# A change to a kernel

A Trainium2 kernel in raw Bass. Each change is traced through the code before it is run; then its result is given, and at the end why.

## The inputs

From the reference program:

~~~python
D_MODEL = 1024
BATCH = 1
SEQ = 512
DEPTH = 2
CHUNK = 64
Q_BLOCK = 128
HEAD_DIM = 64
A_HEADS = 4
A_V_DIM = 2 * HEAD_DIM
B_HEADS = 8
B_KV_HEADS = 2
B_GROUP = B_HEADS // B_KV_HEADS
WINDOW = 128
W_CHUNKS = WINDOW // CHUNK
BAND = (W_CHUNKS + 1) * CHUNK
C_HEADS = 8
IDX_HEADS = 4
IDX_DIM = 32
TOPK_MAX = 256
NUM_BUCKETS = 32
MAX_DISTANCE = 1024
REL_HEADS = A_HEADS + B_HEADS + C_HEADS
N_BRANCH = 3
BRANCH_WIDTH = 512
N_GROUPS = 4
EXPERTS_PER_GROUP = 4
N_EXPERTS = N_GROUPS * EXPERTS_PER_GROUP
TOP_E = 2
EXPERT_FF = 256
EPS = 1e-6
NEG = -1e30
COL_SIZES = (A_HEADS * 2 * HEAD_DIM, A_HEADS * 2 * HEAD_DIM, A_HEADS * A_V_DIM,
             B_HEADS * HEAD_DIM, B_KV_HEADS * HEAD_DIM, B_KV_HEADS * HEAD_DIM,
             C_HEADS * HEAD_DIM, HEAD_DIM, HEAD_DIM,
             IDX_HEADS * IDX_DIM, IDX_DIM, IDX_HEADS)
IN_COLS = sum(COL_SIZES)
kernel_name = 'hybrid_chunk_causal_block'
_drawn_inputs = setup_inputs
def setup_inputs(seed: int = 0) -> dict:
    key = jax.random.key(seed)
    ks = jax.random.split(key, 20)
    def nrm(k, shape, scale):
        return jax.random.normal(k, shape, jnp.float32) * scale
    return {
        'x': nrm(ks[0], (BATCH, SEQ, D_MODEL), 1.0),
        'rel_bias': nrm(ks[1], (NUM_BUCKETS, REL_HEADS), 0.5),
        'norm_mix_g': 1.0 + nrm(ks[2], (DEPTH, D_MODEL), 0.05),
        'w_in': nrm(ks[3], (DEPTH, D_MODEL, IN_COLS), D_MODEL ** -0.5),
        'qk_norm_g': 1.0 + nrm(ks[4], (DEPTH, N_BRANCH, 2, HEAD_DIM), 0.05),
        'diff_lambda': nrm(ks[5], (DEPTH, 4, HEAD_DIM), 0.1),
        'diff_subln_g': 1.0 + nrm(ks[6], (DEPTH, A_V_DIM), 0.05),
        'sinks': nrm(ks[7], (DEPTH, B_HEADS), 0.5),
        'w_branch': nrm(ks[8], (DEPTH, N_BRANCH, BRANCH_WIDTH, D_MODEL), BRANCH_WIDTH ** -0.5),
        'w_gate': nrm(ks[9], (DEPTH, D_MODEL, N_BRANCH * D_MODEL), D_MODEL ** -0.5),
        'b_gate': nrm(ks[10], (DEPTH, N_BRANCH * D_MODEL), 0.02),
        'w_out': nrm(ks[11], (DEPTH, D_MODEL, D_MODEL), D_MODEL ** -0.5),
        'norm_ffn_g': 1.0 + nrm(ks[12], (DEPTH, D_MODEL), 0.05),
        'w_router_group': nrm(ks[13], (DEPTH, D_MODEL, N_GROUPS), D_MODEL ** -0.5),
        'b_router_group': nrm(ks[14], (DEPTH, N_GROUPS), 0.01),
        'w_router_expert': nrm(ks[15], (DEPTH, D_MODEL, N_EXPERTS), D_MODEL ** -0.5),
        'b_router_expert': nrm(ks[16], (DEPTH, N_EXPERTS), 0.01),
        'w_ff_gate': nrm(ks[17], (DEPTH, N_EXPERTS, D_MODEL, EXPERT_FF), D_MODEL ** -0.5),
        'w_ff_up': nrm(ks[18], (DEPTH, N_EXPERTS, D_MODEL, EXPERT_FF), D_MODEL ** -0.5),
        'w_ff_down': nrm(ks[19], (DEPTH, N_EXPERTS, EXPERT_FF, D_MODEL), EXPERT_FF ** -0.5),
    }
def setup_inputs(seed=0):
    import zlib
    import numpy as np
    out = dict(_drawn_inputs(seed))
    spreads = {}
    factors = {'sinks': 8.0, 'b_gate': 2.763, 'b_router_group': 3.116, 'b_router_expert': 3.148}
    for name, (base, spread) in spreads.items():
        noise = np.random.default_rng([zlib.crc32(name.encode()), seed]).standard_normal(out[name].shape)
        drawn = base * np.exp(spread * noise) if base else spread * noise
        out[name] = __import__('jax').numpy.asarray(drawn.astype(out[name].dtype))
    for name, factor in factors.items():
        out[name] = (out[name] * factor).astype(out[name].dtype)
    return out
~~~

## The kernel

This version passes the check below. Parts that the changes do not touch are left out, as marked.

~~~python
import itertools
import math
from contextlib import ExitStack
import numpy as np
import concourse.bass as bass
from concourse import mybir
F32 = mybir.dt.float32
F32R = mybir.dt.float32r
I32 = mybir.dt.int32
ALU = mybir.AluOpType
ACT = mybir.ActivationFunctionType
AX = mybir.AxisListType
P = 128
D_MODEL, SEQ, DEPTH = 1024, 512, 2
CHUNK, HD = 64, 64
A_HEADS, B_HEADS, B_KV, C_HEADS = 4, 8, 2, 8
# ... lines 17 to 20 left out
N_BRANCH, WIDTH = 3, 512
N_GROUPS, PER_GROUP = 4, 4
# ... lines 23 to 28 left out
TT = SEQ // P
KT = D_MODEL // P
RAW_SLOTS = 3
UNIT_KT = 2
SPAN = 640
CAPACITY = P
# ... lines 35 to 45 left out
EXPERT_AT = [PER_GROUP * (e % N_GROUPS) + e // N_GROUPS for e in range(N_EXPERTS)]
# ... lines 47 to 52 left out
class Job:
    def __init__(self, g):
# ... lines 55 to 59 left out
        else:
# ... lines 61 to 63 left out
            first = A_HEADS + 2 * self.pair
# ... lines 65 to 123 left out
def hybrid_block(nc, x, rel_bias, norm_mix_g, w_in, qk_norm_g, diff_lambda, diff_subln_g, sinks, w_branch,
# ... lines 125 to 139 left out
    def sem(name):
        return ctx.enter_context(nc.semaphore(name))
    with ctx:
# ... lines 143 to 162 left out
        xn = mixed[:, :, :].rearrange("p (t a) n -> p t (a n)", a=2)
        chunk_rows = (ptmp[:, :, :], mixed[:, 0:TT, :])
        ytmp = sb("ytmp", [P, SEQ])
# ... lines 166 to 176 left out
        ident = sb("ident", [P, P])
# ... lines 178 to 212 left out
        pick = score[:, 464:592].rearrange("p (k t e) -> p k t e", k=2, t=TT)
        both = hT_hi[:, 4, 0:64].rearrange("p (t e) -> p t e", t=TT)
        pick_token = hT_hi[:, 4, 64:192].rearrange("p (k t e) -> p k t e", k=2, t=TT)
        best, second, latest = (score[:, n:n + 5 * TT].rearrange("p (t g) -> p t g", t=TT) for n in (592, 612, 632))
        prod = score[:, 656:784].rearrange("p (k t e) -> p k t e", k=2, t=TT)
# ... lines 218 to 225 left out
        rank = sb("rank", [P, 2, TT])
# ... lines 227 to 240 left out
        slot_weight = sb("slot_weight", [P, N_EXPERTS])
        over_weight = sb("over_weight", [P, 8])
        pick_weight = score[:, 848:976].rearrange("p (k t e) -> p k t e", k=2, t=TT)
        mix_gain = probs[:, 2:4, :].rearrange("p a n -> p (a n)")
        gather_rows = probs[:, :, :].rearrange("p (b a) n -> p b (a n)", b=2)
# ... lines 246 to 251 stand in the diff
        def down_rows(e):
            return work[:, (PIECES * e + 2) % RING].rearrange("p (k c) n -> p k (c n)", k=2)
        banks = [ctx.enter_context(nc.psum_tensor(f"bank{i}", [P, 512], F32)) for i in range(8)]
        G = banks[0:4]
        S = banks[4:6]
# ... lines 257 to 262 stand in the diff
        toep = nc.dram_tensor("toeplitz_dram", (REL_HEADS, SPAN), F32, kind="Internal").ap()
        stair = nc.dram_tensor("staircase_dram", (REL_HEADS, P * (SPAN + 1)), F32, kind="Internal").ap()
        xn_dram = nc.dram_tensor("normed_dram", (SEQ, D_MODEL), F32, kind="Internal").ap()
        pre_i = sem("pre_i")
        pre_c = sem("pre_c")
        pre_b = sem("pre_b")
# ... lines 269 to 271 left out
        stair_in = sem("stair_in")
# ... lines 273 to 282 left out
        raw_in = [sem(f"raw_in{i}") for i in range(RAW_SLOTS)]
        split_hi = sem("split_hi")
        split_done = sem("split_done")
        unit_used = sem("unit_used")
        par_turned = sem("par_turned")
        gain_spread = sem("gain_spread")
# ... lines 289 to 294 stand in the diff
        gains_ready = sem("gains_ready")
        ss_act = sem("ss_act")
        ss_dve = sem("ss_dve")
        ms_done = sem("ms_done")
        rs_done = sem("rs_done")
        xn_done = sem("xn_done")
# ... lines 301 to 327 left out
        pair_in = [sem("pair_in0"), sem("pair_in1")]
# ... lines 329 to 347 left out
        slots_in = sem("slots_in")
        slots_counted = sem("slots_counted")
        slots_known = sem("slots_known")
        piece_in = [sem(f"piece_in{i}") for i in range(RING)]
        first_half = sem("first_half")
        gathered = [[sem(f"gathered{i}_{l}") for i in range(2)] for l in range(DEPTH)]
        et_turned = sem("et_turned")
        et_act = sem("et_act")
        et_dve = sem("et_dve")
        gu_done = sem("gu_done")
        silu_done = sem("silu_done")
        hid_done = sem("hid_done")
        hid_turned = sem("hid_turned")
        hidT_hi = sem("hidT_hi")
        hidT_done = sem("hidT_done")
        down_hi = sem("down_hi")
# ... lines 364 to 370 left out
        w_counted = sem("w_counted")
        w_known = sem("w_known")
        early_sems = [par, row_par, gain_in, gain_spread, gain_ready, hi_by_act, *raw_in, split_hi, split_done, unit_used, par_turned, pcol_ready,
                      lam_summed, lam_exped, gains_ready, ss_act, ss_dve, ms_done, rs_done, xn_done, nt_done,
                      nhi_done, nlo_done, g_done, g_free, chunk_copied, squared, reduced, cms_done, crs_done,
# ... lines 376 to 385 stand in the diff
        e_known = sem("e_known")
        e_got = [sem(f"e_got_{l}") for l in range(DEPTH)]
        e_turned = sem("e_turned")
        e_et = sem("e_et")
        e_gu = sem("e_gu")
# ... lines 391 to 407 left out
        def unit_source(unit, l):
            kind = unit[0]
            if kind == "in":
                _, c0, w = P_CHUNKS[unit[1]]
                src, u = layer_of(w_in, l)[:, :, c0:c0 + w], unit[2]
            elif kind == "gate":
                _, n, c, u = unit
                c0 = n * D_MODEL + c * 512
                src = layer_of(w_gate, l)[:, :, c0:c0 + 512]
            elif kind == "y":
                _, n, c, u = unit
                src = w_branch.rearrange("l n w d -> (l n) w d")[l * N_BRANCH + n:l * N_BRANCH + n + 1, :, c * 512:c * 512 + 512]
            else:
                _, c, u = unit
                src = layer_of(w_out, l)[:, :, c * 512:c * 512 + 512]
            src = src[:, u * UNIT_KT * P:(u + 1) * UNIT_KT * P, :]
# ... lines 424 to 432 left out
        def _(sp):
            def constants():
                for r in (0, 20):
                    sp.dma_start(part_sum[r:r + 20, :], identity[0:20, 0:20]).then_inc(pre_c, 16)
                for dst, src in ((o_rows[:, 1, 0, :], before), (eids[:, :], expert_ids), (tokens[:, :], token_ids)):
                    sp.dma_start(dst, src).then_inc(pre_c, 16)
# ... lines 439 to 442 left out
            def parameters(l):
# ... lines 444 to 459 left out
                sp.dma_start(sink_row[:, :], layer_of(sinks, l).broadcast_to([P, B_HEADS])).then_inc(row_par, 16)
                sp.dma_start(lconst[:, :], layer_of(layer_consts, l).broadcast_to([P, 2])).then_inc(row_par, 16)
                sp.dma_start(br[:, 0:4], layer_of(b_router_group, l).broadcast_to([P, 4])).then_inc(row_par, 16)
                sp.dma_start(br[:, 4:20], layer_of(b_router_expert, l).broadcast_to([P, 16])).then_inc(row_par, 16)
# ... lines 464 to 469 left out
            def bias_rows(l, gh, dst, done):
                if l == 0:
                    sp.wait_ge(stair_in, 16 * (gh + 1))
# ... lines 473 to 501 left out
            sp.dma_start(ident[:, :], identity).then_inc(pre_i, 16)
# ... lines 503 to 512 left out
            for l in range(DEPTH):
                for n in range(RAW_SLOTS, len(units)):
# ... lines 515 to 531 left out
                    if 0 <= h < REL_HEADS and l == 0:
# ... lines 533 to 536 left out
                        if h:
                            sp.wait_ge(stair_in, 16 * h)
                        sp.dma_start(steps, copies).then_inc(stair_in, 16)
                for n in range(PIECES * N_EXPERTS):
# ... lines 541 to 551 left out
                    if part < 2:
                        for half, w in enumerate((w_ff_gate, w_ff_up)):
                            src = layer_of(w, l)[:, EXPERT_AT[e], part * 512:(part + 1) * 512, :]
                            sp.dma_start(work[:, slot, :, half * FF:(half + 1) * FF],
                                         src.rearrange("a (k p) n -> p (a k) n", p=P)).then_inc(piece_in[slot], 16)
# ... lines 557 to 567 left out
                def over_weights(i):
                    e = sp.value_load(over_expert[0:1, i:i + 1], min_val=0, max_val=N_EXPERTS - 1)
                    le = l * N_EXPERTS + e
                    for part in range(PIECES):
# ... lines 572 to 579 left out
                        if part < 2:
                            for half, w in enumerate((w_ff_gate, w_ff_up)):
                                src = w.rearrange("l e d f -> (l e) d f")[bass.ds(le, 1), part * 512:(part + 1) * 512, :]
                                sp.dma_start(work[:, slot, :, half * FF:(half + 1) * FF],
                                             src.rearrange("a (k p) n -> p (a k) n", p=P)).then_inc(piece_in[slot], 16)
                        else:
                            src = w_ff_down.rearrange("l e f d -> (l e) f d")[bass.ds(le, 1)]
                            sp.dma_start(work[:, slot].rearrange("p (k c) n -> p k (c n)", k=2),
                                         src.rearrange("a (k p) n -> p (a k) n", p=P)).then_inc(piece_in[slot], 16)
                over_blocks(sp, over_weights)
                if l < DEPTH - 1:
                    sp.wait_ge(et_turned, 2 * N_EXPERTS)
# ... lines 592 to 716 left out
        def _(pe):
# ... lines 718 to 751 left out
            def router_parts(a, first, end):
# ... lines 753 to 757 left out
                for q in range(4):
                    kt = 4 * a + q
# ... lines 760 to 768 left out
            def keep_warm(n):
                for _ in range(n):
                    nc.tensor.matmul(T[0][:, :], hT_hi[:, 0, 0:P], hT_hi[:, 0, :], start=True, stop=True)
            def out_tail(first_unit):
                def unit_tile(u, t):
                    n = first_unit + u
                    pe.wait_ge(split_done, n + 1)
                    for kk in range(UNIT_KT):
                        kt = u * UNIT_KT + kk
# ... lines 778 to 795 left out
            def rows_chunk(k, first_unit, width, lhs_hi, lhs_lo, between=None, n_units=UNITS_K):
                out_banks = banks[4:8] if k == OUT_CHUNK else G
                for u in range(n_units):
# ... lines 799 to 802 left out
                    for t in range(TT):
# ... lines 804 to 807 left out
                        for kk in range(UNIT_KT):
                            kt = u * UNIT_KT + kk
# ... lines 810 to 836 left out
            def index_logits(first):
                if first == 0:
                    pe.wait_ge(t_free, T_BLOCKS["I"])
                else:
                    pe.wait_ge(relu_done, first)
# ... lines 842 to 846 left out
            def dense_step(group):
                kind, n, c, u, t, kk, first, last_of_bank, last_of_unit = group
# ... lines 849 to 857 left out
                kt = u * UNIT_KT + kk
# ... lines 859 to 941 left out
            def turn_gathered(e):
                pe.wait_ge(gathered[l][e % 2], 16 * (e // 2 + 1))
                if e >= 1:
                    pe.wait_ge(et_act, e)
                    pe.wait_ge(et_dve, e)
                for a in range(2):
                    for q in range(4):
                        dt = 4 * a + q
# ... lines 950 to 955 stand in the diff
                    pe.wait_ge(et_dve, e + 1)
                if e >= 2:
                    pe.wait_ge(hid_done, e - 1)
                for part in range(2):
                    n = PIECES * e + part
                    pe.wait_ge(piece_in[n % RING], 32 * (n // RING + 1))
                    for kk in range(4):
# ... lines 963 to 968 stand in the diff
                                                work[:, n % RING, kk, :], start=(kt == 0), stop=(kt == KT - 1))
                    last.then_inc(first_half if part == 0 else gu_done, 1)
            def turn_hidden(e):
                pe.wait_ge(hid_done, e + 1)
                if e >= 2:
                    pe.wait_ge(hidT_done, e - 1)
                for f in range(2):
                    last = nc.tensor.transpose(T[e % 2][:, f * P:(f + 1) * P],
                                               sq[:, e % 2, FF + f * P:FF + (f + 1) * P], ident[:, :])
                last.then_inc(hid_turned, 1)
            def down(e):
                pe.wait_ge(hidT_done, e + 1)
# ... lines 981 to 983 left out
                for c in range(2):
# ... lines 985 to 988 left out
                    for f in range(2):
                        part = slice(f * P, (f + 1) * P)
                        if e == N_EXPERTS - 1:
                            last = nc.tensor.matmul(G[2 + c][:, :], pT[:, e % 2, part],
# ... lines 993 to 995 left out
                        last = three(G[2 + c][:, :], hid_hi[:, e % 2, part], hid_lo[:, e % 2, part], w_hi[:, c, f, :],
# ... lines 997 to 999 left out
            for l in range(DEPTH):
# ... lines 1001 to 1010 left out
                nc.tensor.transpose(G[TT - 1][:, 0:N_ROWS], prow[:, :],
                                    ident[0:N_ROWS, 0:N_ROWS]).then_inc(par_turned, 1)
# ... lines 1013 to 1040 left out
                for t in range(TT):
                    pe.wait_ge(parts_copied, 1 + t // (TT - 1))
                    last = nc.tensor.matmul(G[2][:, 20 * t:20 * t + 20], ytmp[0:40, t * P:(t + 1) * P], part_sum[:, :],
                                            start=True, stop=True)
                last.then_inc(logits_summed, 1)
                keep_warm(18)
                pe.wait_ge(picked, 1)
                every = both[:, :, :].rearrange("p t e -> p (t e)")
                nc.tensor.matmul(S[1][:, 0:TT * N_EXPERTS], upper[:, :], every, start=True, stop=False)
                for t in range(1, TT):
                    last = nc.tensor.matmul(S[1][:, t * N_EXPERTS:TT * N_EXPERTS], ones[:, :],
                                            every[:, 0:(TT - t) * N_EXPERTS], start=False, stop=(t == TT - 1))
                last.then_inc(counted, 1)
                keep_warm(5)
                for k in range(2):
                    pe.wait_ge(onehot_ready, k + 1)
                    for t in range(TT):
# ... lines 1058 to 1066 stand in the diff
                    if e == 0:
                        pe.wait_ge(over_summed, 1)
                        nc.tensor.matmul(T[1][:, 0:N_EXPERTS], ones[:, :].bitcast(F32), tile_sum[:, :], start=True,
                                         stop=True).then_inc(over_counted, 1)
                    if e == 1:
# ... lines 1072 to 1079 left out
                    if e < N_EXPERTS - 1:
                        turn_gathered(e + 1)
# ... lines 1082 to 1096 left out
                    if e == N_EXPERTS - 1:
                        turn_gathered(e + 1)
                def over_block(i):
                    if i == 0:
                        pe.wait_ge(et_act, N_EXPERTS + 1)
                        pe.wait_ge(et_dve, N_EXPERTS + 1)
# ... lines 1103 to 1111 left out
                    for part in range(2):
                        n = PIECES * (N_EXPERTS + i) + part
                        pe.wait_ge(piece_in[n % RING], 32 * (n // RING + 1))
                        for kk in range(4):
                            kt = 4 * part + kk
# ... lines 1117 to 1139 left out
        def _(act):
# ... lines 1141 to 1150 left out
            def norm_hi(t):
                for a in range(2):
                    act.wait_ge(nt_done, 2 * t + a + 1)
                    nc.scalar.activation(hT_hi[:, 4 * a:4 * a + 4, t * P:(t + 1) * P],
                                         banks[4 + 2 * (t % 2) + a][:, :].rearrange("p (q n) -> p q n", q=4),
                                         ACT.Copy).then_inc(nhi_done, 1)
# ... lines 1157 to 1161 left out
            def turned_hi(a, t):
                act.wait_ge(nt_done, KT + 4 * a + t + 1)
                dst = (oT_hi, hT_hi)[a][:, 0:4, t * P:(t + 1) * P]
                nc.scalar.activation(dst, banks[4 + t][:, :].rearrange("p (q n) -> p q n", q=4),
                                     ACT.Copy).then_inc(nhi_done, 1)
# ... lines 1167 to 1169 left out
            def chunk_out(c):
# ... lines 1171 to 1173 left out
                for t in range(TT):
# ... lines 1175 to 1178 left out
                    if name == "Av":
                        nc.scalar.activation(av[:, t, :], ps[:, :], ACT.Copy).then_inc(g_free, 1)
                        continue
                    if name == "I":
# ... lines 1183 to 1187 left out
                        nc.scalar.activation(iw[:, t, :], ps[:, 288:292], ACT.Copy).then_inc(chunk_copied, 1)
                        w = 64
                    elif name == "Bkv":
                        nc.scalar.activation(bv[:, t, :], ps[:, 128:256], ACT.Copy)
                        nc.scalar.activation(rows[:, t, 256:384], ps[:, 0:128], ACT.Copy).then_inc(chunk_copied, 1)
                        w = 128
                    else:
                        nc.scalar.activation(rows[:, t, :], ps[:, :], ACT.Copy).then_inc(chunk_copied, 1)
# ... lines 1196 to 1209 left out
            def turned_out(c):
                name = P_CHUNKS[c][0]
                for b in range(T_BLOCKS[name]):
                    n = fills[0]
                    act.wait_ge(t_done, n + 1)
                    src = turn_banks[b][:, :]
# ... lines 1216 to 1225 left out
                    nc.scalar.activation(dst, src, ACT.Copy, scale=gain).then_inc(t_free, 1)
                    fills[0] += 1
            def index_relu(n):
# ... lines 1229 to 1232 left out
                nc.scalar.activation(probs[:, n % 4, 0:nk], S[n % 2][:, 0:nk], ACT.Relu).then_inc(relu_done, 1)
# ... lines 1234 to 1242 left out
            def copy_turned(job, m):
# ... lines 1244 to 1246 left out
                if job.turns == 1 and job.pair is not None:
                    nc.scalar.activation(pT_bufs[job.g % 2][:, 0:2, 0:job.nk],
                                         T[0][:, 0:2 * job.nk].rearrange("p (m n) -> p m n", m=2),
                                         ACT.Copy).then_inc(t_free, 1)
                    return
                nc.scalar.activation(pT_bufs[job.g % 2][:, m, 0:job.nk], T[0][:, 0:job.nk], ACT.Copy).then_inc(t_free, 1)
            def pair_hi(q, src):
                act.wait_ge(g_done, 4 * (dense_chunk("y", q // 4, 1) + 1))
                nc.scalar.activation(oT_hi[:, q % 4, :], src, ACT.Copy).then_inc(ohi_done, 1)
            def attention():
                for s in range(SLOTS):
# ... lines 1258 to 1271 left out
                    if ended and ended.pair is not None and ended.i == TT - 1:
                        act.wait_ge(pv_done, valued(ended.g))
                        if ended.pair in SPLIT_SLOT:
                            nc.scalar.activation(held[ended.pair // 4][:, ended.u, :], O[:, :],
                                                 ACT.Copy).then_inc(o_free, 1)
# ... lines 1277 to 1279 left out
                    if b is not None:
                        act.wait_ge(t_done, rows_fill[b] + 1)
                        nc.scalar.activation(oT_hi[:, b, :], T[0][:, :], ACT.Copy,
                                             scale=sub_gain[:, 0:1]).then_inc(ohi_done, 1)
                    for kind, n, c, _, t, _, _, last_of_bank, _ in groups_of(s):
                        if kind == "gate" and last_of_bank:
                            act.wait_ge(g_done, 4 * dense_chunk("gate", n, c) + t + 1)
                            if n == 2:
                                act.wait_ge(pv_done, valued(A_JOBS - 1))
                                act.wait_ge(s_done, SCORED[A_JOBS + TT * B_HEADS // 2 - 1])
                            row = ROW_BGATE + n * KT + c * 4 + t
                            nc.scalar.activation(gates[n][c * 4 + t], G[t][:, :], ACT.Tanh, scale=0.5,
                                                 bias=pcol[:, row:row + 1]).then_inc(g_free, 1)
                for dt in range(KT):
# ... lines 1294 to 1304 stand in the diff
                if e == 0:
                    act.wait_ge(et_first, 4)
                    act.sem_inc(et_act, 1)
                else:
                    last.then_inc(et_act, 1)
            def weights_hi(e):
                n = PIECES * e + 2
                act.wait_ge(piece_in[n % RING], 16 * (n // RING + 1))
                for c in range(2):
                    if e:
                        act.wait_ge(down_done, 2 * (e - 1) + c + 1)
                    nc.scalar.activation(w_hi[:, c, :, :], down_rows(e)[:, :, c * 512:(c + 1) * 512],
                                         ACT.Copy).then_inc(down_hi, 1)
            def rows_down(e):
# ... lines 1319 to 1323 left out
                nc.scalar.activation(xn[:, e % 4, 0:512], G[2][:, :], ACT.Copy,
                                     scale=slot_weight[:, EXPERT_AT[e]:EXPERT_AT[e] + 1]).then_inc(y_act, 1)
            def table_rows():
                for a in range(2):
                    act.wait_ge(pre_mm, a + 1)
                    nc.scalar.activation(akT[0:REL_HEADS, a, 0:SPAN // 2], S[a][0:REL_HEADS, 0:SPAN // 2],
                                         ACT.Copy, scale=-1.0).then_inc(pre_row, 1)
            for l in range(DEPTH):
# ... lines 1332 to 1335 left out
                for t in range(3):
                    if t == (0 if l else 1):
                        for a in range(2):
                            act.wait_ge(gain_spread, a + 1)
                            nc.scalar.activation(mix_gain[:, a * 512:(a + 1) * 512], G[a][:, :],
                                                 ACT.Copy).then_inc(gain_ready, 1)
# ... lines 1342 to 1346 left out
                nc.scalar.activation(pcol[:, :], G[TT - 1][:, 0:N_ROWS], ACT.Copy).then_inc(pcol_ready, 1)
# ... lines 1348 to 1358 left out
                nc.scalar.activation(w_hi[:, n % 2, :, :], raw[:, n % RAW_SLOTS, :, :], ACT.Copy).then_inc(hi_by_act, 1)
# ... lines 1360 to 1373 left out
                act.dma_start(slot_id, slot_ids).then_inc(slots_in, 16)
# ... lines 1375 to 1387 left out
                for t in range(TT):
                    nc.scalar.activation(xn[:, t, :], X[:, t, :], ACT.Copy, scale=row_rs[:, 1, t:t + 1]).then_inc(xn_done, 1)
                    act.wait_ge(xn_done, 2 * TT + t + 1)
                    act.dma_start(xn_dram[t * P:(t + 1) * P, :], xn[:, t, :]).then_inc(xn_out, 16)
# ... lines 1392 to 1395 left out
                for e in range(N_EXPERTS + 1):
                    if e < N_EXPERTS:
                        act.wait_ge(gu_done, e + 1)
                        if e >= 2:
                            act.wait_ge(hid_done, e - 1)
                        nc.scalar.activation(sq[:, e % 2, 0:FF], G[e % 2][:, 0:FF], ACT.Silu).then_inc(silu_done, 1)
# ... lines 1402 to 1410 left out
                def over_act(i):
# ... lines 1412 to 1418 left out
                    nc.scalar.activation(sq[:, 0, 0:FF], G[0][:, 0:FF], ACT.Silu).then_inc(e_silu, 1)
# ... lines 1420 to 1428 left out
        def _(v):
            links = [0]
            def link(ins):
                links[0] += 1
                ins.then_inc(dve[l], 1)
                v.wait_ge(dve[l], links[0])
            def norm_scale(t):
                v.wait_ge(rs_done, t + 1)
                for a in range(2):
                    cols = slice(a * 512, (a + 1) * 512)
                    nc.vector.scalar_tensor_tensor(xn[:, t, cols], X[:, t, cols], row_rs[:, 0, t:t + 1],
                                                   mix_gain[:, cols], ALU.mult, ALU.mult).then_inc(xn_done, 1)
# ... lines 1441 to 1448 left out
            def out_rows(t, c):
                v.wait_ge(g_done, 4 * (OUT_CHUNK + c) + t + 1)
                rows = X[:, t, c * 512:(c + 1) * 512]
                src = banks[4 + t] if c == 0 else G[t]
                nc.vector.tensor_tensor(rows, src[:, :], rows, ALU.add).then_inc(g_free, 1)
# ... lines 1454 to 1459 left out
            def mix_out():
# ... lines 1461 to 1471 left out
                nc.vector.tensor_tensor_reduce(ptmp[:, 1, :], X[:, TT - 1, 512:1024], X[:, TT - 1, 512:1024], 1.0, 0.0,
                                               ALU.mult, ALU.add, row_ss[:, 2, TT - 1:TT]).then_inc(ss_dve, 1)
# ... lines 1474 to 1476 left out
                nc.vector.tensor_scalar(row_ms[:, 1, :], row_ss[:, 1, :], 1.0 / D_MODEL, EPS, ALU.mult,
                                        ALU.add).then_inc(ms_done, 1)
# ... lines 1479 to 1482 left out
            def chunk_stats(c):
# ... lines 1484 to 1486 left out
                for t in range(TT):
                    v.wait_ge(squared, n_red[0] + 1)
                    nc.vector.tensor_reduce(ss[:, t, :],
                                            sq[:, n_red[0] % 2, 0:heads * HD].rearrange("p (g d) -> p g d", d=HD),
                                            AX.X, ALU.add).then_inc(reduced, 1)
                    n_red[0] += 1
                v.wait_ge(reduced, n_red[0])
                nc.vector.tensor_scalar(head_ms[:, c % 2, 0:heads * TT], head_ss[:, c % 2, 0:heads * TT],
                                        1.0 / HD, EPS, ALU.mult, ALU.add).then_inc(cms_done, 1)
                n_cms[0] += 1
            def chunk_scale(c):
# ... lines 1498 to 1507 left out
                src = chunk_rows[c % 2]
# ... lines 1509 to 1517 left out
                first = 384 if name == "I" else 256
# ... lines 1519 to 1523 left out
            def index_score(i):
# ... lines 1525 to 1529 left out
                for h in range(IDX_HEADS):
# ... lines 1531 to 1533 left out
                    if h == 0:
                        nc.vector.tensor_scalar(dst, probs[:, n % 4, 0:nk], w, 0.0, ALU.mult,
                                                ALU.add).then_inc(relu_used, 1)
                    else:
                        nc.vector.scalar_tensor_tensor(dst, probs[:, n % 4, 0:nk], w, dst, ALU.mult,
                                                       ALU.add).then_inc(relu_used, 1)
# ... lines 1540 to 1550 left out
            def soft(job):
# ... lines 1552 to 1562 left out
                else:
                    tile_bias = [pair_bias[job.pair % 2][:, m, :] for m in range(2)]
                    if job.i == 0:
                        v.wait_ge(pair_in[job.pair % 2], 64 * (job.pair // 2 + 1))
# ... lines 1567 to 1579 left out
                first = 2 * P * (scored_together(g) and g % 2)
# ... lines 1581 to 1599 left out
            def rows_out(job):
# ... lines 1601 to 1606 left out
                if i == TT - 1:
# ... lines 1608 to 1613 left out
                    nc.vector.tensor_scalar(o_ms[:, b % 2, :], o_ss[:, b % 2, :], 1.0 / P, EPS, ALU.mult,
                                            ALU.add).then_inc(oms_done, 1)
# ... lines 1616 to 1630 left out
            def branch_out(n, c, t):
# ... lines 1632 to 1636 left out
                if n == 0:
                    nc.vector.scalar_tensor_tensor(gate, gate, 1.0, G[t][:, :], ALU.add, ALU.mult).then_inc(g_free, 1)
                    return
                link(nc.vector.scalar_tensor_tensor(G[t][:, :], gate, 1.0, G[t][:, :], ALU.add, ALU.mult))
                if n == 1:
                    nc.vector.tensor_tensor(gates[0][dt], gates[0][dt], G[t][:, :], ALU.add).then_inc(g_free, 1)
                else:
                    nc.vector.tensor_tensor(G[t][:, :], gates[0][dt], G[t][:, :], ALU.add).then_inc(y2_sum, 1)
# ... lines 1645 to 1681 left out
            def first_only(flags, values, least):
# ... lines 1683 to 1687 left out
                link(nc.vector.tensor_tensor(flags, ordered, latest.unsqueeze(3).broadcast_to([P, TT, 5, 4]),
                                             ALU.is_equal))
            def route():
                for n, rows in enumerate((slice(0, 3 * P), slice(3 * P, 4 * P))):
                    v.wait_ge(logits_done, n + 1)
                    nc.vector.tensor_copy(ytmp[0:40, rows], G[n][0:40, rows]).then_inc(parts_copied, 1)
                v.wait_ge(logits_summed, 1)
                raw_logits = G[2][:, 0:20 * TT].rearrange("p (t n) -> p t n", t=TT)
                v.wait_ge(rs_done, TT + 1)
                link(nc.vector.tensor_tensor(logit[:, :, :], raw_logits,
                                             row_rs[:, 1, :].unsqueeze(2).broadcast_to([P, TT, 20]), ALU.mult))
                link(nc.vector.tensor_tensor(logit[:, :, :], logit[:, :, :],
                                             br[:, :].unsqueeze(1).broadcast_to([P, TT, 20]), ALU.add))
# ... lines 1701 to 1703 left out
                link(nc.vector.scalar_tensor_tensor(beaten, is_best, LOWEST, sets, ALU.mult, ALU.add))
                link(nc.vector.tensor_reduce(second, beaten, AX.X, ALU.max))
                first_only(is_second, beaten, second)
                for k, chosen in enumerate((is_best, is_second)):
                    dst = pick[:, k].rearrange("p t (g e) -> p t g e", g=4)
                    last = nc.vector.tensor_tensor(dst, is_best[:, :, 0, :].unsqueeze(3).broadcast_to([P, TT, 4, 4]),
                                                   chosen[:, :, 1:5, :], ALU.mult)
                link(last)
                nc.vector.tensor_tensor(both[:, :, :], pick[:, 0], pick[:, 1], ALU.add).then_inc(picked, 1)
                nc.vector.tensor_tensor(pick_token, pick, tokens[:, :].unsqueeze(1).unsqueeze(3).broadcast_to(
                    [P, 2, TT, N_EXPERTS]), ALU.mult)
                v.wait_ge(counted, 1)
                earlier = S[1][:, 0:TT * N_EXPERTS].rearrange("p (t e) -> p t e", t=TT)
                link(nc.vector.tensor_tensor(prod, pick, earlier.unsqueeze(1).broadcast_to([P, 2, TT, N_EXPERTS]),
                                             ALU.mult))
                link(nc.vector.tensor_reduce(rank[:, :, :], prod, AX.X, ALU.add))
                v.wait_ge(slots_in, 16)
                for k in range(2):
# ... lines 1722 to 1730 stand in the diff
                link(nc.vector.tensor_tensor(four(0), logit[:, :, 0:4],
                                             best[:, :, 0].unsqueeze(2).broadcast_to([P, TT, 4]), ALU.subtract))
                link(nc.vector.memset(rt[:, 1, :], 0.0))
                for n, values in ((14, best), (15, second)):
                    link(nc.vector.tensor_tensor(four(9), is_best[:, :, 0, :], values[:, :, 1:5], ALU.mult))
                    link(nc.vector.tensor_reduce(one(n), four(9), AX.X, ALU.add))
                nc.vector.tensor_tensor(rt[:, 1, 0:TT], one(15), one(14), ALU.subtract).then_inc(rexp_in, 1)
                link(nc.vector.tensor_tensor(prod, pick, eids[:, :].unsqueeze(1).unsqueeze(1).broadcast_to(
                    [P, 2, TT, N_EXPERTS]), ALU.mult))
                link(nc.vector.tensor_reduce(eid[:, :, :], prod, AX.X, ALU.add))
                nc.vector.tensor_reduce(tile_sum[:, :], both[:, :, :].bitcast(F32).rearrange("p t e -> p e t"),
                                        AX.X, ALU.add).then_inc(over_summed, 1)
            def route_over():
                one = lambda n: rt[:, n, 0:TT]
                v.wait_ge(over_counted, 1)
                for m in range(MORE):
                    ids = slice(m * N_EXPERTS, (m + 1) * N_EXPERTS)
                    last = nc.vector.scalar_tensor_tensor(over_ids[:, ids], T[1][:, 0:N_EXPERTS],
                                                          (m + 1) * CAPACITY + 0.5, block_ids[:, ids],
# ... lines 1750 to 1756 left out
                link(nc.vector.scalar_tensor_tensor(more, from_zero, N_EXPERTS - 0.5, past, ALU.is_gt, ALU.add))
                link(nc.vector.scalar_tensor_tensor(expert, more, -float(N_EXPERTS), from_zero, ALU.mult, ALU.add))
                nc.vector.tensor_copy(over_expert[:, :], expert).then_inc(over_known, 1)
                v.wait_ge(rexp_out, 1)
                link(nc.vector.tensor_reduce(one(10), rt[:, 0, :].rearrange("p (t g) -> p t g", g=4), AX.X, ALU.add))
                link(nc.vector.tensor_scalar(one(11), rt[:, 1, 0:TT], 1.0, None, ALU.add))
# ... lines 1763 to 1806 left out
            def et_out(e):
                v.wait_ge(et_turned, 2 * e + 2)
                if e >= 2:
                    v.wait_ge(gu_done, e - 1)
# ... lines 1811 to 1813 left out
                last.then_inc(et_dve, 1)
            def experts():
                et_out(0)
                route_rest()
                for e in range(N_EXPERTS + 1):
# ... lines 1819 to 1821 left out
                    if e < N_EXPERTS:
                        v.wait_ge(silu_done, e + 1)
                        if e >= 2:
                            v.wait_ge(hid_turned, e - 1)
                        nc.vector.tensor_tensor(sq[:, e % 2, FF:2 * FF], sq[:, e % 2, 0:FF], G[e % 2][:, FF:2 * FF],
                                                ALU.mult).then_inc(hid_done, 1)
# ... lines 1828 to 1837 left out
                    if e == N_EXPERTS - 1:
                        v.wait_ge(hid_turned, e + 1)
                        nc.vector.tensor_copy(pT[:, e % 2, 0:FF], T[e % 2][:, 0:FF]).then_inc(hidT_done, 1)
                        et_out(e + 1)
                    elif e < N_EXPERTS:
                        v.wait_ge(hid_turned, e + 1)
                        if e >= 2:
                            v.wait_ge(down_done, 2 * (e - 1))
                        nc.vector.tensor_copy(hid_hi[:, e % 2, :], T[e % 2][:, 0:FF]).then_inc(hidT_hi, 1)
                        v.wait_ge(hidT_hi, e + 1)
                        nc.vector.tensor_tensor(hid_lo[:, e % 2, :], T[e % 2][:, 0:FF],
                                                hid_hi[:, e % 2, :].bitcast(F32), ALU.subtract).then_inc(hidT_done, 1)
# ... lines 1850 to 1855 left out
                    if e == 4:
                        v.wait_ge(e_counted, 1)
                        nc.vector.tensor_copy(over_weight[:, :], T[1][:, 392:400])
                        nc.vector.tensor_scalar(over_slot[:, :], T[1][:, 384:392], float(SEQ), None,
                                                ALU.add).then_inc(e_known, 1)
# ... lines 1861 to 1999 left out
~~~

## The check

Each version is built for the chip and then run in the instruction-level simulator with its race detector on. The run must end, and the outputs must be finite and agree with the reference within bounds. A version can fail by a data race, a semaphore race, a deadlock, NaN or inf, wrong values, a read of memory that it has not written, or a refusal by the build. The simulator fills memory that was never written with NaN and refuses most reads of bytes that still belong to an earlier tile.

## Change 1, to the kernel above

~~~diff
--- before.py
+++ after.py
@@ -246,6 +246,7 @@
         et = ptmp[:, :, :].rearrange("p (b a) n -> p b (a n)", b=2)
         slot_id = o_rows[:, 0, 0, :]
         over_onehot = raw[:, 0].rearrange("p a (t s) -> p a t s", s=CAPACITY)
+        first_onehot = ytmp[:, :].rearrange("p (t s) -> p t s", s=CAPACITY)
         slot_onehot = hT_hi[:, 5:7, :].rearrange("p a (t s) -> p a t s", s=CAPACITY)
         block_at = {1: 0, 2: 2 * P, 3: 5 * P}
         hid_hi, hid_lo = (hT_lo[:, n, :].rearrange("p (b f) -> p b f", b=2) for n in (4, 5))
@@ -257,6 +258,7 @@
         T = banks[6:8]
         O = banks[7]
         turn_banks = (T[0], T[1], S[0], S[1])
+        first_banks = (S[0], G[1], G[2], G[3])
         mid = nc.dram_tensor("residual_dram", (SEQ, D_MODEL), F32, kind="Internal").ap()
         rows_in = (x.rearrange("b t d -> (b t) d"), mid)
         rows_out = (mid, out.rearrange("b t d -> (b t) d"))
@@ -289,6 +291,8 @@
         gain_ready = sem("gain_ready")
         hi_by_act = sem("hi_by_act")
         et_first = sem("et_first")
+        first_hot = sem("first_hot")
+        first_turned = sem("first_turned")
         pcol_ready = sem("pcol_ready")
         lam_summed = sem("lam_summed")
         lam_exped = sem("lam_exped")
@@ -376,10 +380,10 @@
                       chunk_normed, t_done, t_free, idx_done, relu_done, relu_used, s_done, soft_done, exp_done,
                       p_ready, pv_done, o_free, oms_done, ors_done, o_scaled, ohi_done, *bias_in, x_back, wrhi_done,
                       wr_split, logits_done, parts_copied, logits_summed, xn_out, picked, counted, onehot_ready,
-                      slots_in, slots_counted, slots_known, stair_in, *pair_in,
+                      slots_in, slots_counted, slots_known, first_hot, stair_in, *pair_in,
                       pair_set, y2_sum, y2_hi]
         late_sems = [rexp_in, rexp_out, over_summed, over_counted, over_known, *piece_in, first_half,
-                     et_first, et_turned, et_act, et_dve, gu_done, silu_done, hid_done, hid_turned, hidT_hi, hidT_done, down_hi,
+                     et_first, first_turned, et_turned, et_act, et_dve, gu_done, silu_done, hid_done, hid_turned, hidT_hi, hidT_done, down_hi,
                      down_lo, down_done, y_act, y_dve, x_stored, w_ready, w_counted, w_known]
         e_hot = sem("e_hot")
         e_counted = sem("e_counted")
@@ -950,6 +954,20 @@
                         last = nc.tensor.transpose(S[a][:, q * P:(q + 1) * P],
                                                    gather_rows[:, e % 2, dt * P:(dt + 1) * P], ident[:, :])
                     last.then_inc(et_turned, 1)
+            def rows_of_first():
+                pe.wait_ge(xn_done, 3 * TT)
+                pe.wait_ge(first_hot, 1)
+                for q in range(4):
+                    for t in range(TT):
+                        last = nc.tensor.matmul(first_banks[q][:, 0:P], xn[:, t, q * P:(q + 1) * P],
+                                                first_onehot[:, t, :], start=(t == 0), stop=(t == TT - 1))
+                    last.then_inc(first_turned if q < 3 else et_turned, 1)
+            def turn_rest_of_first():
+                pe.wait_ge(gathered[l][0], 16)
+                for q in range(4):
+                    last = nc.tensor.transpose(S[1][:, q * P:(q + 1) * P],
+                                               gather_rows[:, 0, (4 + q) * P:(5 + q) * P], ident[:, :])
+                last.then_inc(et_turned, 1)
             def gate_up(e):
                 if e:
                     pe.wait_ge(et_act, e + 1)
@@ -963,6 +981,8 @@
                         kt = 4 * part + kk
                         if e == 0 and part == 0:
                             pe.wait_ge(et_first, kk + 1)
+                        if e == 0 and kt == 2:
+                            turn_rest_of_first()
                         if e == 0 and kt == 4:
                             pe.wait_ge(et_dve, 1)
                         last = nc.tensor.matmul(G[e % 2][:, :], et[:, e % 2, kt * P:(kt + 1) * P],
@@ -1058,9 +1078,9 @@
                         last = nc.tensor.matmul(S[0][:, 0:N_EXPERTS], slot_onehot[:, k, t, :], pick_token[:, k, t, :],
                                                 start=(k + t == 0), stop=(k == 1 and t == TT - 1))
                 last.then_inc(slots_counted, 1)
-                keep_warm(16)
+                keep_warm(4)
                 pe.wait_ge(slots_known, 1)
-                turn_gathered(0)
+                rows_of_first()
                 for e in range(N_EXPERTS + 1):
                     if e < N_EXPERTS:
                         gate_up(e)
@@ -1294,11 +1314,15 @@
                     act.wait_ge(y2_sum, dt + 1)
                     nc.scalar.activation(hT_hi[:, dt, :], G[dt % 4][:, :], ACT.Copy, scale=0.5).then_inc(y2_hi, 1)
             def et_out(e):
-                act.wait_ge(et_turned, 2 * e + 1)
+                if e:
+                    act.wait_ge(et_turned, 2 * e + 1)
                 if e >= 2:
                     act.wait_ge(gu_done, e - 1)
                 for q in range(4):
-                    last = nc.scalar.activation(et[:, e % 2, q * P:(q + 1) * P], S[0][:, q * P:(q + 1) * P], ACT.Copy,
+                    if e == 0:
+                        act.wait_ge(first_turned if q < 3 else et_turned, q + 1 if q < 3 else 1)
+                    src = first_banks[q][:, 0:P] if e == 0 else S[0][:, q * P:(q + 1) * P]
+                    last = nc.scalar.activation(et[:, e % 2, q * P:(q + 1) * P], src, ACT.Copy,
                                                 scale=pcol[:, ROW_FFN + q:ROW_FFN + q + 1])
                     if e == 0:
                         last.then_inc(et_first, 1)
@@ -1722,9 +1746,16 @@
                     nc.vector.tensor_tensor(slot_onehot[:, k], slot_id.unsqueeze(1).broadcast_to([P, TT, CAPACITY]),
                                             rank[:, k].unsqueeze(2).broadcast_to([P, TT, CAPACITY]),
                                             ALU.is_equal).then_inc(onehot_ready, 1)
+                chosen, place = prod[:, :, :, 0], prod[:, 0, :, 1]
+                first = EXPERT_AT[0]
+                link(nc.vector.scalar_tensor_tensor(chosen, rank[:, :, :], 1.0, pick[:, :, :, first], ALU.add, ALU.mult))
+                link(nc.vector.scalar_tensor_tensor(place, chosen[:, 0], -1.0, chosen[:, 1], ALU.add, ALU.add))
                 v.wait_ge(slots_counted, 1)
                 nc.vector.tensor_scalar(slot_token[:, :], S[0][:, 0:N_EXPERTS], float(SEQ), None,
                                         ALU.add).then_inc(slots_known, 1)
+                nc.vector.tensor_tensor(first_onehot, slot_id.unsqueeze(1).broadcast_to([P, TT, CAPACITY]),
+                                        place.unsqueeze(2).broadcast_to([P, TT, CAPACITY]),
+                                        ALU.is_equal).then_inc(first_hot, 1)
             def route_rest():
                 four = lambda n: rt[:, n, :].rearrange("p (t g) -> p t g", g=4)
                 one = lambda n: rt[:, n, 0:TT]
~~~

### Trace

1. The hunks in order.
- `first_onehot` views `ytmp` [P,512] as [P,4,128].
- `first_banks` = banks 4, 1, 2, 3.
- Semaphores `first_hot` and `first_turned` are new, one in `early_sems`, one in `late_sems`.
- PE gains `rows_of_first` (banks 4, 1, 2, 3) and `turn_rest_of_first` (bank 5).
- `gate_up(0)` calls the latter at kt 2.
- `keep_warm(16)` becomes 4, and `turn_gathered(0)` gives way to `rows_of_first()`.
- ACT `et_out(0)` takes its four blocks from `first_banks` under finer waits.
- DVE gains `chosen` and `place` inside `prod`, and the write of `first_onehot`.

2. Is the new matmul the same data as the transpose? `matmul(first_banks[q][:, 0:P], xn[:, t, q*P:(q+1)*P], first_onehot[:, t, :])` gives lhsT.T @ rhs. That is features on 128 output partitions and slots on 128 columns, summed over tokens for t = 0..3. The old path transposed gathered rows of `xn_dram`, which the ACT DMA fills from this same `xn`. The gain is still applied by `scale=pcol[:, ROW_FFN + q...]`. Features 0..511 come from q = 0..3, and `turn_rest_of_first` transposes columns (4+q)*P, so 512..1023. Layout and coverage agree. Each output is 512 bytes per partition in one bank, and each start flag opens its own bank.

3. Do the one-hot values match the slot order? `chosen` = (rank + 1) * pick, with shapes [P,2,4] throughout. `place` = chosen0 - 1 + chosen1. A token whose best or second choice is this expert gets rank; any other token gets -1. The two picks of a token are distinct, since `beaten` lowers the best before the second is taken. `slot_onehot` compares the same `rank` with the same `slot_id`, so slots coincide. A rank of 128 or more or a value of -1 matches no slot. Empty slots now hold zero in the first half.
`EXPERT_AT[0]` = 4*0 + 0 = 0, which is also the index of the weights and of `slot_weight` for e = 0.

4. Can `prod` be overwritten or read stale? Its last reader before, `tensor_reduce(rank...)`, is linked, so it is complete. `chosen` is linked before `place` reads it, and `place` is linked before `first_onehot` reads it. The columns 0 and 1 of the innermost axis are disjoint. The next visible writer is in `route_rest`, `link(... prod, pick, eids ...)`. It comes after several linked DVE instructions, each later in the strict FIFO queue than the one-hot. A wait on such a later completion covers the earlier read. All operands are SBUF, at full partitions, so no quadrant mismatch arises.

5. Is `ytmp` free? Its printed reader is the `logits_summed` matmul, and DVE waits `logits_summed, 1` before going on. PE then waits `first_hot, 1` before reading. A further user in omitted DVE lines cannot be checked. On dtype, `ytmp` and `xn` carry no printed F32R marker; `ytmp` already serves as a matmul operand with `part_sum`. Mixed precision is not shown, though the dtype of `mixed` stands in left-out lines.

6. Is `xn` complete? `norm_scale` increments `xn_done` twice for each t, so 8, and the ACT loop adds 4. ACT's own `wait_ge(xn_done, 2*TT + t + 1)` confirms the base of 8. PE waits 12. The first later writer of `xn` printed is `rows_down(0)` on the output of `down(0)`, issued on PE after `rows_of_first`, whose results have then been consumed. No overlap there.

7. PSUM banks.
- Bank 4: DVE reads it for `slot_token` and increments `slots_known`; PE waits it before writing.
- Banks 1 and 2 were read in `route` ahead of `picked`, through `parts_copied` and the linked logit step; PE waited `picked`.
- Bank 3's earlier readers precede `xn` through `out_rows` and the normalisation.
- Bank 5 held `earlier`, read by a linked DVE step before the one-hots.

After the reads: `gate_up(0)` writes bank 0 with its own matmuls. It reaches its end after `et_first` 4, so ACT has finished with banks 4, 1, 2, 3. `gate_up(1)` on bank 1, `down(0)` on banks 2 and 3, and `turn_gathered(1)` on bank 4 all follow. `turn_gathered(1)` also waits `et_dve` 1 for bank 5. Interleaving the transposes does not disturb the open group, since it lies in bank 0.

8. Counts by hand. q = 0, 1, 2 bring `first_turned` to 1, 2, 3, and q = 3 brings `et_turned` to 1. ACT waits exactly 1, 2, 3, then `et_turned` 1. PE at kt 0 waits `et_first` 1, at kt 1 waits 2, at kt 2 waits 3, then gathers 16 and transposes, `et_turned` 2. At kt 3 it waits 4, at kt 4 it waits `et_dve` 1, which DVE gives after `et_turned` 2. For e = 1 the waits are 3 and 4, met by `turn_gathered(1)`. At a middle e = 8 they are 17 and 18, at e = 16 they are 33 and 34, unchanged. SP's `2 * N_EXPERTS` keeps its meaning too.

9. Is there a cycle? DVE's `et_out(0)` now depends on ACT's first three copies, because the second `et_turned` follows `et_first` 3. `rexp_in` is issued only in `route_rest`, after DVE `et_out(0)`. A wait on `rexp_in` placed on ACT ahead of its `et_out(0)` would close a cycle. The ACT lines between the `xn_out` DMAs and the expert loop are left out, so this order is not visible. Nothing printed puts it that way round. The piece 0 load and the gather show no dependence on `et_turned` 2.

10. Can ACT's earlier write of `et` hit a user of `ptmp`? `et[:, 0, 0:512]` is `ptmp[:, 0, :]`. The printed scratch write is to `ptmp[:, 1, :]`, ordered by `ss_dve`, then the statistics, then `xn_done`. ACT's first copy follows `first_turned` 1, hence PE's wait for `xn_done` 12 and `first_hot`. That chain orders it.

11. Clears. PE's waits on `xn_done` and `first_hot` sit next to its wait on `slots_known`, all early ones, and ahead of its first `et_turned`. A clear that respected `slots_known` through any later PE increment also respects these. The clear lines are omitted. `first_turned` shares the life of `et_first`. Two more semaphores must fit the 256 on the core, of which some are reserved; the total cannot be formed.

12. Weighing. No certain fault stands. What remains is unseen: ACT order around `rexp_in`, the clear of early semaphores, and the semaphore total. The riskiest new access is PE's write to bank 4 after the DVE read, closed by `pe.wait_ge(slots_known, 1)`, followed by the read of `first_onehot`, closed by `pe.wait_ge(first_hot, 1)`. The forecast is a pass.

Verdict before the run: it passes the check (chance of passing: 80 in 100).

### Result

The version passed the check. It also gave the right result on a Trainium2 chip.

## Why change 1 passed

A near version failed with a data race:

~~~text
PsumBankConflict: PSUM bank conflict (core 0): Activation READ(bank4) and the earlier PE WRITE(bank4) both use PSUM bank 4, partitions 0-31, and nothing orders them: the earlier instruction is PE instruction #2445 and engine Activation is only synchronized with PE instructions through #2436.
Prior Instruction I-6088 :  PE Matmult out=[dt.float32@bank4_set+384:[[512, 128], [1, 128]]] in=[dt.float32@ytmp_set:[[512, 128], [1, 128]], dt.float32@mixed_set+384:[[4096, 128], [1, 128]]] start_tensor_calc=True stop_tensor_calc=False tile_size=(128, 128) tile_position=(0, 0) 
[cut]
~~~

From that version to this one:

~~~diff
--- before.py
+++ after.py
@@ -259,4 +259,5 @@
         O = banks[7]
         turn_banks = (T[0], T[1], S[0], S[1])
+        first_banks = (S[0], G[1], G[2], G[3])
         mid = nc.dram_tensor("residual_dram", (SEQ, D_MODEL), F32, kind="Internal").ap()
         rows_in = (x.rearrange("b t d -> (b t) d"), mid)
@@ -959,5 +960,5 @@
                 for q in range(4):
                     for t in range(TT):
-                        last = nc.tensor.matmul(S[0][:, q * P:(q + 1) * P], xn[:, t, q * P:(q + 1) * P],
+                        last = nc.tensor.matmul(first_banks[q][:, 0:P], xn[:, t, q * P:(q + 1) * P],
                                                 first_onehot[:, t, :], start=(t == 0), stop=(t == TT - 1))
                     last.then_inc(first_turned if q < 3 else et_turned, 1)
@@ -1321,5 +1322,6 @@
                     if e == 0:
                         act.wait_ge(first_turned if q < 3 else et_turned, q + 1 if q < 3 else 1)
-                    last = nc.scalar.activation(et[:, e % 2, q * P:(q + 1) * P], S[0][:, q * P:(q + 1) * P], ACT.Copy,
+                    src = first_banks[q][:, 0:P] if e == 0 else S[0][:, q * P:(q + 1) * P]
+                    last = nc.scalar.activation(et[:, e % 2, q * P:(q + 1) * P], src, ACT.Copy,
                                                 scale=pcol[:, ROW_FFN + q:ROW_FFN + q + 1])
                     if e == 0:
~~~

The easiest place to break is the overlap inside expert 0. ACT copies block q on `first_turned` q+1 while PE, with no wait between blocks, already issues the matmuls of the next ones.

The near version put all four blocks in `S[0][:, q * P:(q + 1) * P]`. Its message fits that. The PE write at `bank4_set+384` with `mixed_set+384` and `start_tensor_calc=True` is q = 3, t = 0, instruction #2445. ACT was synchronized only through #2436. With four matmuls per block and consecutive ids, that is the last matmul of q = 0. The ACT read is therefore likely the copy of block 0, disjoint in columns but in the same bank.

`first_banks = (S[0], G[1], G[2], G[3])` gives each block its own bank: 4, 1, 2, 3. Each copy's wait covers the last matmul into the bank it reads. The PSUM page decides the case: two engines must be ordered by bank × quadrant, not by address, and disjoint columns still collide.

The banks are free in time. `slots_known` closes bank 4, and `route` has read banks 1 and 2 before `picked`. Their next PE uses follow `gate_up(0)`, which passes `et_first` 4. Expert 0's gate matmuls use bank 0, and the late transposes use bank 5.

The trace in hindsight. The forecast was right. Steps 7 and 8 hold the deciding facts: blocks in banks 4, 1, 2, 3, waits of 1, 2, 3 and then `et_turned` 1, and reuse only after `et_first` 4. The main risk, though, was never put as a question: ACT reading one block while PE writes the next. Step 12 ranked the write to bank 4 after the DVE read as riskiest instead.

Steps 5, 9 and 11 rested on left-out lines. The message prints `dt.float32` for both `ytmp` and `mixed`, which settles step 5's dtype doubt. The pass shows no deadlock from step 9's `rexp_in` order, no reported race on `ytmp` or in the clears, and a semaphore total that builds.

To carry over. When a single wait for several PSUM blocks is split so that one engine drains block q while PE fills block q+1, check that the blocks lie in different banks, not merely different columns, and that each bank's earlier and later users are ordered.
